# A change to a kernel

A Trainium2 kernel in raw Bass. Each change is traced through the code before it is run; then its result is given, and at the end why.

## The inputs

From the reference program:

~~~python
D_MODEL = 1024
BATCH = 1
SEQ = 256
DEPTH = 2
HEAD_DIM = 64
NORM_EPS = 1e-6
A_HEADS = 8
A_WIDTH = A_HEADS * HEAD_DIM
A_PATTERNS = ((128, 1), (512, 4), (2048, 16))
A_ROT_DIMS = HEAD_DIM // 4
A_ROPE_THETA = 500000.0
B_Q_HEADS = 8
B_KV_HEADS = 2
B_Q_WIDTH = B_Q_HEADS * HEAD_DIM
B_KV_WIDTH = B_KV_HEADS * HEAD_DIM
B_ROPE_THETA = 10000.0
GRID_W = 64
Q_BLOCK = 128
IN_SPLITS = (A_WIDTH, A_WIDTH, A_WIDTH, B_Q_WIDTH, B_KV_WIDTH, B_KV_WIDTH, D_MODEL, D_MODEL)
IN_COLS = sum(IN_SPLITS)
IN_OFFSETS = tuple(int(v) for v in np.cumsum(IN_SPLITS)[:-1])
N_EXPERTS = 32
N_GROUPS = 4
EXPERTS_PER_GROUP = N_EXPERTS // N_GROUPS
TOP_K = 2
D_FF_EXPERT = D_MODEL // 2
MOE_BLOCK = 256
kernel_name = "hybrid_dilated_gqa_grouped_moe_block"
_drawn_inputs = setup_inputs
def setup_inputs(seed: int = 0) -> dict:
    key = jax.random.key(seed)
    ks = jax.random.split(key, 18)
    def nrm(k, shape, scale):
        return jax.random.normal(k, shape, jnp.float32) * scale
    return {
        "x": nrm(ks[0], (BATCH, SEQ, D_MODEL), 1.0),
        "c": nrm(ks[1], (BATCH, D_MODEL), 1.0),
        "w_ada": nrm(ks[2], (DEPTH, D_MODEL, 6 * D_MODEL), 0.5 * D_MODEL ** -0.5),
        "b_ada": nrm(ks[3], (DEPTH, 6 * D_MODEL), 0.02),
        "g_mix": 1.0 + nrm(ks[4], (DEPTH, D_MODEL), 0.02),
        "w_in": nrm(ks[5], (DEPTH, D_MODEL, IN_COLS), D_MODEL ** -0.5),
        "qn_a": 1.0 + nrm(ks[6], (DEPTH, HEAD_DIM), 0.02),
        "kn_a": 1.0 + nrm(ks[7], (DEPTH, HEAD_DIM), 0.02),
        "qn_b": 1.0 + nrm(ks[8], (DEPTH, HEAD_DIM), 0.02),
        "kn_b": 1.0 + nrm(ks[9], (DEPTH, HEAD_DIM), 0.02),
        "w_pa": nrm(ks[10], (DEPTH, A_WIDTH, D_MODEL), A_WIDTH ** -0.5),
        "w_pb": nrm(ks[11], (DEPTH, B_Q_WIDTH, D_MODEL), B_Q_WIDTH ** -0.5),
        "w_out": nrm(ks[12], (DEPTH, D_MODEL, D_MODEL), D_MODEL ** -0.5),
        "g_ffn": 1.0 + nrm(ks[13], (DEPTH, D_MODEL), 0.02),
        "w_router": nrm(ks[14], (D_MODEL, N_EXPERTS), D_MODEL ** -0.5),
        "w_gate": nrm(ks[15], (DEPTH, N_EXPERTS, D_MODEL, D_FF_EXPERT), D_MODEL ** -0.5),
        "w_up": nrm(ks[16], (DEPTH, N_EXPERTS, D_MODEL, D_FF_EXPERT), D_MODEL ** -0.5),
        "w_down": nrm(ks[17], (DEPTH, N_EXPERTS, D_FF_EXPERT, D_MODEL), D_FF_EXPERT ** -0.5),
    }
def setup_inputs(seed=0):
    import zlib
    import numpy as np
    out = dict(_drawn_inputs(seed))
    spreads = {}
    factors = {'g_mix': 5.549, 'qn_a': 8.0, 'kn_a': 5.848, 'qn_b': 8.0, 'kn_b': 5.854}
    for name, (base, spread) in spreads.items():
        noise = np.random.default_rng([zlib.crc32(name.encode()), seed]).standard_normal(out[name].shape)
        drawn = base * np.exp(spread * noise) if base else spread * noise
        out[name] = jnp.asarray(drawn.astype(out[name].dtype))
    for name, factor in factors.items():
        out[name] = (out[name] * factor).astype(out[name].dtype)
    return out
~~~

## The kernel

This version passes the check below. Parts that the changes do not touch are left out, as marked.

~~~python
from contextlib import ExitStack
import numpy as np
import concourse.bass as bass
from concourse import mybir
ALU = mybir.AluOpType
ACT = mybir.ActivationFunctionType
AX = mybir.AxisListType
F32 = mybir.dt.float32
I32 = mybir.dt.int32
P = 128
D = 1024
T = 256
DEPTH = 2
DC = D // P
TT = T // P
E = 64
HA = 8
KVB = 2
NH = 2 * HA
AW = HA * E
IN_COLS = 3 * AW + AW + 2 * KVB * E + 2 * D
NE = 32
NG = 4
EG = NE // NG
FF = D // 2
FC = FF // P
W = 64
NBLK = T // W
SLOTS = 2 * T
SPAD = SLOTS + W
EPS = 1e-6
QSCALE = E ** -0.5
MASKED = -1e37
RSQRT_MAGIC = 1597463007.0
SCRATCH = 512
WARM = (30, 12, 42, 14)
RING = 6
RW = 4096
C_ID, C_ONE, C_UP, C_MASK = 0, 128, 256, 384
C_COSA, C_SINA = 896, 928
C_COSB, C_SINB = 960, 1088
C_IOTA, C_DESC = 1216, 1728
NCONST = 1736
def constants():
    k = np.zeros((P, NCONST), np.float32)
    k[:, C_ID:C_ID + P] = np.eye(P)
    k[:, C_ONE:C_ONE + P] = 1.0
    k[:, C_UP:C_UP + P] = np.triu(np.ones((P, P)), 1)
    t = np.arange(T)
    gap = np.abs(t[:, None] - t[None, :])
    count = (gap <= 64).astype(int) + (gap % 4 == 0) + (gap % 16 == 0)
    mask = np.where(count > 0, np.log(np.maximum(count, 1)) / QSCALE, MASKED)
    def rotary(pos, half, theta):
        freq = np.float32(theta) ** (-np.arange(half, dtype=np.float32) / np.float32(half))
        ang = (pos.astype(np.float32)[:, None] * freq.astype(np.float32)).astype(np.float32).astype(np.float64)
        cos, sin = np.cos(ang), np.sin(ang)
        return np.concatenate([cos, cos], 1), np.concatenate([-sin, sin], 1)
    ca, sa = rotary(t, 8, 500000.0)
    cr, sr = rotary(t // 64, 16, 10000.0)
    cc, sc = rotary(t % 64, 16, 10000.0)
    cb, sb = np.concatenate([cr, cc], 1), np.concatenate([sr, sc], 1)
    for n in range(TT):
        rows = slice(n * P, (n + 1) * P)
        k[:, C_MASK + n * T:C_MASK + (n + 1) * T] = mask[rows]
        k[:, C_COSA + n * 16:C_COSA + (n + 1) * 16] = ca[rows]
# ... lines 66 to 71 left out
ADA = [(l, jp, cp) for l in range(DEPTH) for jp in range(3) for cp in range(4)]
Z_KINDS = ["qa", "ka", "kb", "qb", "va"]
ZN = [(k, t) for k in Z_KINDS for t in range(TT)]
QN = [(k, t) for k in ("qa", "ka", "kb", "qb") for t in range(TT)]
ADA_BATCHES = len(ADA) // 4
Z_COLS = {"qa": (0, 512), "ka": (512, 512), "va": (1024, 512), "qb": (1536, 512), "kb": (2048, 256)}
GATE_COL = IN_COLS - 2 * D
AFTER_Z = {0: range(4, 8), 1: range(16, 20)}
IN_HEADS = {0: range(8, 16), 1: range(20, 24)}
BATCHES = {0: range(1, 4), 1: range(4, 6)}
def z_filler(l, n):
    return [AFTER_Z[l][n - 1]] if n else []
def filler(l, h):
    return [("gate", h)] + ([("ada", IN_HEADS[l][h // 2])] if h % 2 and h // 2 < len(IN_HEADS[l]) else [])
def next_item(l, h):
    heads = range(3) if h < 0 else [h + 3]
    return [f[1] for i in heads if i < NH for f in filler(l, i) if f[0] == "ada"]
def weight_items():
    items = [("ada", n) for n in range(4)]
    for l in range(DEPTH):
        for n, k in enumerate(Z_KINDS):
            items += [("z", l, k)] + [("ada", a) for a in z_filler(l, n)]
        for h in range(NH):
            for f in filler(l, h):
                if f[0] == "ada":
                    items.append(f)
                elif f[1] % 4 == 0:
                    items.append(("gate", l, f[1] // 4))
        items += [("pa", l), ("pb", l), ("out", l, 0), ("out", l, 1)]
        for e in range(NE + 1):
            items += [(w, l, e) for w in ("wg", "wu") if e < NE and e != 2]
            items += [("wd", l, e - 1)] if e else []
    return items
def rows_taken(l, h):
    if h < 0:
        return [BATCHES[l][0]]
    return [f[1] // 4 for f in filler(l, h) if f[0] == "ada" and f[1] % 4 == 3]
def psum_groups():
    g = [("XT", q) for q in range(4)]
    for l in range(DEPTH):
        g += [("MS", l, 0), ("RB", l, 0)]
        if l == 0:
            g.append(("AC",))
        for n, k in enumerate(Z_KINDS):
            g += [("Z", l, k, t) for t in range(TT)]
            if n:
                g += [("QT", l, Z_KINDS[n - 1], t) for t in range(TT)]
        for h in range(NH + 1):
            if h < NH:
                g.append(("S", l, h))
            if h >= 1:
                g.append(("PT", l, h - 1))
            if h < NH:
                for f in filler(l, h):
                    if f[0] == "gate" and f[1] % 2 == 0:
                        g.append(("G", l, f[1] // 2))
            if h >= 2 and (h - 2) % 4 == 0:
                g.append(("O", l, (h - 2) // 4))
        for n in ("PA", "PB", "OUT"):
            g += [(n, l, q) for q in range(4)]
        g += [("MS", l, 1), ("RB", l, 1)]
        g += [("RT", l)] + [("H2", l, q) for q in range(4)]
        g += [("CNT", l), ("POS", l), ("START", l)]
        g += [("XS", l, c) for c in range(DC)] + [("WT", l, q) for q in range(2)]
# ... lines 136 to 139 left out
NBANK = 7
def plan_banks():
    place, before, owner, full = {}, {}, [None] * NBANK, [0] * NBANK
    n = 0
    for g in psum_groups():
        if g[0] == "MOE":
            before[g] = [o for o in owner if o is not None]
            for b in range(NBANK):
                owner[b] = g
# ... lines 149 to 152 left out
        else:
            b = n % (NBANK - 1)
            n += 1
        before[g] = [owner[b]] if owner[b] is not None else []
        full[b] += 1
        place[g] = (b, full[b])
        owner[b] = g
    return place, before
def build(nc, x, c, w_ada, b_ada, g_mix, w_in, qn_a, kn_a, qn_b, kn_b, w_pa, w_pb, w_out, g_ffn,
          w_router, w_gate, w_up, w_down, const, out, overflow_at=W):
    place, before = plan_banks()
    items = weight_items()
    index = {it: n for n, it in enumerate(items)}
    ctx = ExitStack()
    with ctx:
        def sb(name, shape, dt=F32):
            return ctx.enter_context(nc.sbuf_tensor(name, shape, dt))
        def sem(name):
            return ctx.enter_context(nc.semaphore(name))
        ring = sb("ring", [P, RING, RW])
        third_up = sb("third_up", [P, RW])
        xT = sb("xT", [P, DC, T])
        hT = sb("hT", [P, DC, T])
        con = sb("con", [P, NCONST])
        g_sb = sb("g_sb", [P, 2, DEPTH, DC])
        qk_gain = sb("qk_gain", [P, 4, DEPTH, E])
        b_sb = sb("b_sb", [P, DEPTH, 6, DC])
        wr_sb = sb("wr_sb", [P, DC + 3, NE])
        c_sb = sb("c_sb", [P, DC])
        cond = sb("cond", [P, DC])
        cond32 = sb("cond32", [P, DC, 32])
        adarow = sb("adarow", [P, 512])
        modraw = sb("modraw", [P, DEPTH, 6, DC])
        mod = sb("mod", [P, DEPTH, 6, DC])
        mscale = sb("mscale", [P, DEPTH, 2, DC])
        ghalf = sb("ghalf", [P, DEPTH, DC])
        nw = sb("nw", [P, 4, 8])
        rstd = sb("rstd", [P, 8])
        diag = sb("diag", [P, TT, P])
        ccol = sb("ccol", [NE, P])
        tables = [sb(f"table{l}", [1, NBLK * NE + 1], I32) for l in range(DEPTH)]
        mx = sb("mx", [P, 2, TT])
        nmax = sb("nmax", [P, 2, TT])
        den = sb("den", [P, 2, TT])
        rden = sb("rden", [P, 2, TT])
        WORK = 19712
        work = sb("work", [P, WORK])
        at = [0]
        def part(n):
            a = work[:, at[0]:at[0] + n]
            at[0] += n
            assert at[0] <= WORK
            return a
        va = part(TT * AW).rearrange("p (t n) -> p t n", t=TT)
        vb = part(TT * KVB * E).rearrange("p (t n) -> p t n", t=TT)
        qT = {k: part(4 * T).rearrange("p (c t) -> p c t", c=4) for k in ("qa", "qb")}
        kz = part(12 * T).rearrange("p (c u t) -> p c u t", c=6, u=2)
        kT = {"ka": kz[:, 0:4], "kb": kz[:, 4:6]}
        zsq = part(2 * AW).rearrange("p (b n) -> p b n", b=2)
        zraw = part(2 * AW).rearrange("p (b n) -> p b n", b=2)
        zq = part(2 * AW).rearrange("p (b n) -> p b n", b=2)
        ztmp = part(2 * AW).rearrange("p (b n) -> p b n", b=2)
        gth = part(2 * DC * T).rearrange("p (b c t) -> p b c t", b=2, c=DC)
        yT = part(2 * 4 * T).rearrange("p (b c t) -> p b c t", b=2, c=4)
        sm = part(2 * TT * T).rearrange("p (b t n) -> p b t n", b=2, t=TT)
        pr = part(2 * TT * T).rearrange("p (b t n) -> p b t n", b=2, t=TT)
        pT = part(2 * TT * T).rearrange("p (b t n) -> p b t n", b=2, t=TT)
        third_gate = work[:, 5120:5120 + RW]
        at[0] = 0
        xs = part(DC * SPAD).rearrange("p (c s) -> p c s", c=DC)
        ys = part(DC * SPAD).rearrange("p (c s) -> p c s", c=DC)
        sel_s = part(TT * SLOTS).rearrange("p (t s) -> p t s", t=TT)
        sel_w = part(TT * SLOTS).rearrange("p (t s) -> p t s", t=TT)
        sel_t = part(TT * SLOTS).rearrange("p (t s) -> p t s", t=TT)
        h2_flat = part(TT * D)
        h2 = h2_flat.rearrange("p (t c n) -> p t c n", t=TT, c=DC)
        wT = part(4 * T).rearrange("p (s t) -> p s t", s=4)
        xblk = part(2 * DC * W).rearrange("p (b c s) -> p b c s", b=2, c=DC)
        th = h2_flat[:, 0:512].rearrange("p (b n) -> p b n", b=2)
        sw = h2_flat[:, 512:1024].rearrange("p (b n) -> p b n", b=2)
        hs = h2_flat[:, 1024:1536].rearrange("p (b n) -> p b n", b=2)
        hx = h2_flat[:, 1536:2048].rearrange("p (b n) -> p b n", b=2)
        yb = sel_s.rearrange("p t s -> p (t s)").rearrange("p (b n) -> p b n", b=2)
        rt = part(24 * TT * NE).rearrange("p (r n) -> p r n", r=24)
        yd = work[:, 0:4 * D].rearrange("p (s d) -> p s d", s=4)
        xin = work[:, 0:TT * D].rearrange("p (t d) -> p t d", t=TT)
        fin = work[:, 4096:4096 + TT * D].rearrange("p (t n c) -> p t n c", t=TT, c=DC)
        ident = con[:, C_ID:C_ID + P]
        ones = con[:, C_ONE:C_ONE + P]
        upper = con[:, C_UP:C_UP + P]
        iota = con[:, C_IOTA:C_IOTA + SLOTS]
        desc = con[:, C_DESC:C_DESC + EG]
        bank = [ctx.enter_context(nc.psum_tensor(f"bank{b}", [P, 512], F32)) for b in range(8)]
        ada_ps = bank[7]
        def ps(g):
            return bank[place[g][0]]
        landed = [sem(f"weights_landed{s}") for s in range(RING)]
        s_third = [sem("third_gate_landed"), sem("third_up_landed")]
        full = [sem(f"bank_full{b}") for b in range(NBANK)]
        s_in = [sem(f"input_landed{n}") for n in range(12)]
        s_xT = sem("xT_chunk_ready")
        s_cexp = sem("cond_tanh")
        s_cond = sem("cond_ready")
        s_ada = sem("ada_item_used")
        s_c32 = sem("cond_copies_ready")
        s_asc = sem("ada_item_scaled")
        s_asum = sem("ada_item_summed")
        s_arow = sem("ada_rows_copied")
        s_acol = sem("ada_columns_landed")
        s_kz = sem("key_zeros_ready")
        s_wz = sem("router_zeros_ready")
        s_mod = sem("mod_ready")
        s_sq = sem("squares_ready")
        s_ms = sem("mean_square_taken")
        s_diag = sem("rstd_diag_ready")
        s_hn = sem("h_normed")
        s_h = sem("h_ready")
        s_z = sem("z_copied")
        s_zq = sem("qk_roped")
        s_qT = sem("qkT_ready")
        s_smx = sem("scores_masked")
        s_nm = sem("neg_max_ready")
        s_exp = sem("probs_ready")
        s_pv = sem("values_done")
        s_pT = sem("probsT_ready")
        s_pn = sem("probs_normalised")
        s_yT = sem("branchT_quad_ready")
        s_g = sem("gate_tanh_ready")
        s_ma = sem("branch_a_gated")
# ... lines 282 to 320 left out
        XC = [s_xsa, s_xsv]
        def released(g):
# ... lines 323 to 352 left out
            if k == "RT":
                return [(s_rexp, l + 1)]
            if k == "H2":
                return [(s_h2, 4 * l + r[1] + 1)]
            if k == "CNT":
# ... lines 358 to 372 left out
        def bank_wait(pe, g):
            for o in before[g]:
                for s, v in released(o):
                    pe.wait_ge(s, v)
        def full_wait(eng, g):
            b, v = place[g]
            eng.wait_ge(full[b], v)
        def full_inc(ins, g):
            ins.then_inc(full[place[g][0]], 1)
        def used(it):
# ... lines 383 to 385 left out
            l = it[1]
            if k in ("wg", "wu", "wd"):
                return {"wg": s_gd, "wu": s_ud, "wd": s_yd}[k], NE * l + it[2] + 1
            if k == "out" and it[2] == 0:
                return s_out0, l + 1
            g = {"z": lambda: ("Z", l, it[2], TT - 1), "gate": lambda: ("G", l, 2 * it[2] + 1),
                 "pa": lambda: ("PA", l, 3), "pb": lambda: ("PB", l, 3), "out": lambda: ("OUT", l, 3)}[k]()
            b, v = place[g]
            return full[b], v
        def slot_of(it):
            return index[it] % RING
        def weights_wait(eng, it):
            n = index[it]
            eng.wait_ge(landed[n % RING], 16 * (n // RING + 1))
        def ada_rows(n):
            return ring[:, slot_of(("ada", n)), :].rearrange("p (c n) -> p c n", c=2)
        def rows_8p(w):
            return w.rearrange("(p c) n -> p c n", p=P)
        def rows_128c(w):
            return w.rearrange("(c p) n -> p c n", p=P)
        def expert_src(k, l, e):
            w = {"wg": w_gate, "wu": w_up, "wd": w_down}[k][l]
            w = w[e] if isinstance(e, int) else w[bass.ds(e, 1)].rearrange("a r n -> (a r) n")
            return rows_128c(w) if k == "wd" else rows_8p(w)
        def load(eng, it):
# ... lines 411 to 413 left out
            if k == "ada":
                l, jp, cp = ADA[it[1]]
                src = rows_8p(w_ada[l])[:, 2 * cp:2 * cp + 2, 2 * jp * D:2 * (jp + 1) * D]
                dst = buf.rearrange("p (c n) -> p c n", c=2)
            elif k == "z":
                a, n = Z_COLS[it[2]]
                src = rows_8p(w_in[it[1]])[:, :, a:a + n]
                dst = buf[:, 0:DC * n].rearrange("p (c n) -> p c n", c=DC)
            elif k == "gate":
                a = GATE_COL + it[2] * 512
                src = rows_8p(w_in[it[1]])[:, :, a:a + 512]
                dst = buf.rearrange("p (c n) -> p c n", c=DC)
            elif k in ("pa", "pb"):
                src = rows_128c((w_pa if k == "pa" else w_pb)[it[1]])
                dst = buf.rearrange("p (c n) -> p c n", c=4)
            elif k == "out":
                src = rows_128c(w_out[it[1]])[:, 4 * it[2]:4 * it[2] + 4, :]
                dst = buf.rearrange("p (c n) -> p c n", c=4)
            else:
                src = expert_src(*it)
                dst = buf.rearrange("p (c n) -> p c n", c=4 if k == "wd" else DC)
            eng.dma_start(dst, src).then_inc(landed[s], 16)
        small = [
            (xin[:, :, :], x[0].rearrange("(t p) d -> p t d", p=P)),
# ... lines 438 to 440 left out
            (g_sb[:, 0], g_mix.rearrange("l (p c) -> p l c", p=P)),
            (g_sb[:, 1], g_ffn.rearrange("l (p c) -> p l c", p=P)),
            (con[:, C_MASK:NCONST], const[:, C_MASK:NCONST]),
            (qk_gain[:, 0], qn_a.partition_broadcast(P)),
            (qk_gain[:, 1], kn_a.partition_broadcast(P)),
            (qk_gain[:, 2], qn_b.partition_broadcast(P)),
            (qk_gain[:, 3], kn_b.partition_broadcast(P)),
            (wr_sb[:, 0:DC, :], w_router.rearrange("(p c) e -> p c e", p=P)),
        ]
        IN_X, IN_CON, IN_C, IN_B, IN_G, IN_TAB, IN_QK, IN_WR = 0, 1, 2, 3, 4, 6, 7, 11
        block = ctx.enter_context(nc.Block())
        @block.sync
        def _(sp):
            def stream(n):
                if n >= RING:
                    sp.wait_ge(*used(items[n - RING]))
                load(sp, items[n])
            for n in range(IN_TAB):
                sp.dma_start(*small[n]).then_inc(s_in[n], 16)
            n = 0
            for l in range(DEPTH):
                first = index[("wg", l, 0)]
                while n < first + 6:
                    stream(n)
                    n += 1
                full_wait(sp, ("S", l, NH - 1))
                sp.dma_start(third_gate.rearrange("p (c n) -> p c n", c=DC), expert_src("wg", l, 2)).then_inc(s_third[0], 16)
                if l:
                    sp.wait_ge(s_ud, NE * (l - 1) + 3)
                sp.dma_start(third_up.rearrange("p (c n) -> p c n", c=DC), expert_src("wu", l, 2)).then_inc(s_third[1], 16)
                first += 6
                while n < first + 6:
                    stream(n)
                    n += 1
                with sp.Fori(2, NE // 2 - 1) as i:
                    for j in range(6):
                        k, _, e0 = items[first + j]
                        e0 -= 2
                        sp.wait_ge(used((k, l, e0))[0], i * 2 + (NE * l + e0 - 1))
                        s = (first + j) % RING
                        sp.dma_start(ring[:, s, :].rearrange("p (c n) -> p c n", c=4 if k == "wd" else DC),
                                     expert_src(k, l, i * 2 + e0)).then_inc(landed[s], 16)
                n = first + 6 * (NE // 2 - 2)
                while n <= index[("wd", l, NE - 1)]:
                    stream(n)
                    n += 1
                sp.wait_ge(s_tab, l + 1)
                count = sp.value_load(tables[l][0:1, NBLK * NE:NBLK * NE + 1], min_val=0, max_val=T)
                with sp.If(count > overflow_at):
                    f = fb[l]
                    with sp.Fori(0, NE) as e:
                        sp.wait_ge(f["down"], e * NBLK + 1)
                        for j, k in enumerate(("wg", "wu", "wd")):
                            sp.dma_start(ring[:, j, :].rearrange("p (c n) -> p c n", c=4 if k == "wd" else DC),
                                         expert_src(k, l, e)).then_inc(f["landed"], 16)
                    sp.wait_ge(f["down"], NE * NBLK + 1)
            sp.wait_ge(s_out, 16 * TT)
        @block.gpsimd
        def _(pool):
            pool.memset(wr_sb[:, DC:DC + 3, :], 0.0).then_inc(s_wz, 1)
            for l in range(DEPTH):
# ... lines 502 to 514 left out
                def tokens(e, j, steady):
                    if steady:
                        pool.wait_ge(s_ud, e + (NE * l - 1))
                    first = pool.value_load(tables[l][0:1, bass.ds(e, 1)] if steady else tables[l][0:1, e:e + 1],
                                            min_val=0, max_val=SLOTS)
                    pool.tensor_copy(xblk[:, j], xs[:, :, bass.ds(first, W)]).then_inc(s_xb, 1)
# ... lines 521 to 534 left out
        def _(act):
            for n, (dst, src) in enumerate(small):
                if n >= IN_TAB:
                    act.dma_start(dst, src).then_inc(s_in[n], 16)
            act.wait_ge(s_in[IN_C], 16)
            act.activation(cond[:, :], c_sb[:, :], ACT.Tanh, scale=0.5).then_inc(s_cexp, 1)
# ... lines 541 to 544 left out
            def ada_columns(b):
                l, jp = ADA[4 * b][:2]
                act.wait_ge(s_arow, b + 1)
                for q in range(4):
                    act.dma_start(modraw[64 * (q % 2):64 * (q % 2) + 64, l, 2 * jp + q // 2, :],
                                  adarow[32 * q:32 * q + 1, :].rearrange("a (p c) -> a p c", c=DC)).then_inc(s_acol, 16)
            def ada_scale(n):
                cp = ADA[n][2]
                weights_wait(act, ("ada", n))
                act.wait_ge(s_cond, 1)
                wt = ada_rows(n)
                act.activation(wt[:, 0, :], wt[:, 0, :], ACT.Copy, scale=cond[:, 2 * cp:2 * cp + 1]).then_inc(s_asc, 1)
            def squares(l, w):
                for cc in range(DC):
                    if w:
                        act.wait_ge(s_x1, 8 * l + cc + 1)
                    elif l:
                        act.wait_ge(s_x2, 8 * (l - 1) + cc + 1)
                    elif cc == 0:
                        act.wait_ge(s_xT, 4)
                    act.activation(hT[:, cc, :], xT[:, cc, :], ACT.Square).then_inc(s_sq, 1)
            def modulate(l, w):
                act.wait_ge(s_mod, 3 * l + 2 * w + 1)
                for cc in range(DC):
                    act.wait_ge(s_hn, DC * (2 * l + w) + cc + 1)
                    act.activation(hT[:, cc, :], hT[:, cc, :], ACT.Identity, bias=mod[:, l, 3 * w, cc:cc + 1],
                                   scale=mscale[:, l, w, cc:cc + 1]).then_inc(s_h, 1)
            def z_out(l, n):
# ... lines 573 to 586 left out
            def qT_out(l, k, t):
                g = ("QT", l, k, t)
                n = 2 if k == "kb" else 4
                full_wait(act, g)
                src = ps(g)[:, 0:n * P].rearrange("p (c t) -> p c t", c=n)
                cols = slice(t * P, (t + 1) * P)
                if k in ("qa", "qb"):
                    act.activation(qT[k][:, :, cols], src, ACT.Copy).then_inc(s_qT, 1)
                else:
                    act.wait_ge(s_kz, l + 1)
                    act.activation(kT[k][0:64, :, 0, cols], src[0:64], ACT.Copy)
                    act.activation(kT[k][64:128, :, 1, cols], src[64:128], ACT.Copy).then_inc(s_qT, 1)
            def exps(l, h):
                b = h % 2
                act.wait_ge(s_nm, NH * l + h + 1)
                if h >= 2:
                    full_wait(act, ("PT", l, h - 2))
                for t in range(TT):
                    src = sm[:, b, t, :] if h < HA else ps(("S", l, h))[:, t * T:(t + 1) * T]
                    ins = act.activation(pr[:, b, t, :], src, ACT.Exp, bias=nmax[:, b, t:t + 1], scale=QSCALE,
                                         accum_out=den[:, b, t:t + 1])
                ins.then_inc(s_exp, 1)
            def pT_out(l, h):
                g = ("PT", l, h)
                full_wait(act, g)
                if h >= 2 and (h - 2) % 4 >= 2:
                    full_wait(act, ("O", l, (h - 2) // 4))
                elif h >= 2:
                    act.wait_ge(s_pv, 4 * l + (h - 2) // 4 + 1)
                act.activation(pT[:, h % 2], ps(g)[:, :].rearrange("p (s t) -> p s t", s=TT), ACT.Copy).then_inc(s_pT, 1)
            def gates(l, p):
                g = ("G", l, p)
                full_wait(act, g)
                act.activation(gth[:, p // 4, 2 * (p % 4):2 * (p % 4) + 2, :],
                               ps(g)[:, :].rearrange("p (c t) -> p c t", c=2), ACT.Tanh, scale=0.5).then_inc(s_g, 1)
            def yT_out(l, q):
                g = ("O", l, q)
                full_wait(act, g)
                act.activation(yT[:, q // 2, 2 * (q % 2):2 * (q % 2) + 2, :],
                               ps(g)[:, :].rearrange("p (c t) -> p c t", c=2), ACT.Copy).then_inc(s_yT, 1)
            for l in range(DEPTH):
# ... lines 628 to 640 left out
                for h in range(NH + 1):
# ... lines 642 to 645 left out
                    if h < NH:
                        for f in filler(l, h):
                            if f[0] == "gate" and f[1] % 2 == 1:
                                gates(l, f[1] // 2)
                    for a in next_item(l, h):
                        ada_scale(a)
                    for b in rows_taken(l, h - 1):
                        ada_columns(b)
                    if h >= 4 and h % 4 == 0:
                        yT_out(l, h // 4 - 1)
                squares(l, 1)
# ... lines 657 to 662 left out
                for q in range(4):
                    g = ("H2", l, q)
                    full_wait(act, g)
                    act.activation(h2[:, q // 2, 4 * (q % 2):4 * (q % 2) + 4, :],
# ... lines 667 to 677 left out
                def tanh_gate(e, j, s_done, s_tanh):
                    act.wait_ge(s_done, e + 1)
                    act.activation(th[:, j], bank[j][:, 0:256], ACT.Tanh, scale=0.5).then_inc(s_tanh, 1)
                def hidden_T(e, j, s_done, s_ready):
                    act.wait_ge(s_done, e + 1)
                    act.activation(hx[:, j], bank[2 + j][:, 0:256], ACT.Copy).then_inc(s_ready, 1)
                def store(row, e, j, s_done, s_stored, bias=0):
                    first = act.value_load(row, min_val=0, max_val=SLOTS)
                    act.wait_ge(s_done, e + 1)
                    act.wait_ge(s_stored, e + bias)
                    act.activation(ys[:, :, bass.ds(first, W)].rearrange("p (j u) s -> p u j s", j=2),
                                   bank[6 + j][:, :].rearrange("p (u j s) -> p u j s", u=4, j=2),
                                   ACT.Copy).then_inc(s_stored, 1)
                def row(e):
                    return tables[l][0:1, e:e + 1] if isinstance(e, int) else tables[l][0:1, bass.ds(e, 1)]
                def step(e, j):
                    n = e + NE * l
                    if not isinstance(e, int) or e < NE:
                        tanh_gate(n, j, s_ud, s_th)
                    if not isinstance(e, int) or e >= 2:
                        store(row(e - 2), n - 2, j, s_yt, s_ys)
                    if not isinstance(e, int) or e < NE:
                        hidden_T(n, j, s_hd, s_hx)
# ... lines 701 to 734 left out
        def _(dve):
            steps = [0]
            def link(ins):
                steps[0] += 1
                ins.then_inc(s_link, 1)
                dve.wait_ge(s_link, steps[0])
            def inv_sqrt(n):
                v, y, nh, t = nw[:, 0, 0:n], rstd[:, 0:n], nw[:, 1, 0:n], nw[:, 2, 0:n]
                link(dve.tensor_scalar(t.bitcast(I32), v.bitcast(I32), 1, None, ALU.logical_shift_right))
                link(dve.tensor_scalar(y.bitcast(I32), t.bitcast(I32), -1.0, RSQRT_MAGIC, ALU.mult, ALU.add))
                dve.tensor_scalar(nh, v, -0.5, None, ALU.mult)
                for _ in range(3):
                    link(dve.tensor_tensor(t, y, y, ALU.mult))
                    link(dve.tensor_tensor(t, t, nh, ALU.mult))
                    link(dve.scalar_tensor_tensor(y, t, 1.5, y, ALU.add, ALU.mult))
# ... lines 750 to 755 left out
            def take_rows(b):
                dve.wait_ge(s_ada, 4 * (b + 1))
                if b >= 2:
                    dve.wait_ge(s_acol, 64 * (b - 1))
                if b == 1:
                    full_wait(dve, ("AC",))
                dve.tensor_copy(adarow[:, :], ada_ps[:, :]).then_inc(s_arow, 1)
            def ada_sum(n):
                cp = ADA[n][2]
                weights_wait(dve, ("ada", n))
                dve.wait_ge(s_asc, n - 3)
                wt = ada_rows(n)
                dve.scalar_tensor_tensor(wt[:, 0, :], wt[:, 1, :], cond[:, 2 * cp + 1:2 * cp + 2], wt[:, 0, :],
                                         ALU.mult, ALU.add).then_inc(s_asum, 1)
# ... lines 770 to 788 left out
            def norm(l, w):
# ... lines 790 to 800 left out
                for cc in range(DC):
                    dve.tensor_tensor(hT[:, cc, :], xT[:, cc, :], ps(g)[:, 0:T], ALU.mult).then_inc(s_hn, 1)
                if w == 0 and l == 0:
                    take_rows(0)
# ... lines 805 to 868 left out
            def normalise(l, h):
                b = h % 2
                dve.wait_ge(s_exp, NH * l + h + 1)
                link(dve.reciprocal(rden[:, b, :], den[:, b, :]))
                for t in range(TT):
                    ins = dve.tensor_scalar(pr[:, b, t, :], pr[:, b, t, :], rden[:, b, t:t + 1], None, ALU.mult)
                ins.then_inc(s_pn, 1)
# ... lines 876 to 893 left out
            def residual(l, name, gate, s):
                for cc in range(DC):
                    g = (name, l, cc // 2)
                    full_wait(dve, g)
                    dve.scalar_tensor_tensor(xT[:, cc, :], ps(g)[:, (cc % 2) * T:(cc % 2 + 1) * T], gate[:, cc:cc + 1],
                                             xT[:, cc, :], ALU.mult, ALU.add).then_inc(s, 1)
            def route(l):
# ... lines 901 to 914 left out
                d = desc.unsqueeze(1).to_broadcast([P, TT * NG, EG])
                def first_max(src, best, onehot):
                    link(dve.tensor_reduce(col(best), tg(src), AX.X, ALU.max))
                    link(dve.tensor_tensor(tg(4), tg(src), bc(best), ALU.is_equal))
                    link(dve.tensor_tensor(tg(4), tg(4), d, ALU.mult))
                    link(dve.tensor_reduce(col(5), tg(4), AX.X, ALU.max))
                    link(dve.tensor_tensor(tg(onehot), tg(4), bc(5), ALU.is_equal))
# ... lines 922 to 966 left out
            def swish(e, j, s_tanh, s_swish, s_hid):
                dve.wait_ge(s_tanh, e + 1)
                dve.scalar_tensor_tensor(sw[:, j], th[:, j], 1.0, bank[j][:, 0:256], ALU.add, ALU.mult).then_inc(s_swish, 1)
                dve.wait_ge(s_swish, e + 1)
                dve.scalar_tensor_tensor(hs[:, j], sw[:, j], 0.5, bank[j][:, 256:512], ALU.mult, ALU.mult).then_inc(s_hid, 1)
            def result(e, j, s_done, s_copied):
                dve.wait_ge(s_done, e + 1)
                dve.tensor_copy(yb[:, j], bank[4 + j][:, :]).then_inc(s_copied, 1)
# ... lines 975 to 1032 left out
        def _(pe):
            order = iter(psum_groups())
            def begin(g):
                assert next(order) == g, g
                bank_wait(pe, g)
# ... lines 1038 to 1046 left out
            def keep_clock(l, n):
                for _ in range(n):
                    pe.transpose(bank[NBANK - 1][:, 0:P], ident, ident)
            def norm(l, w):
                g = ("MS", l, w)
                begin(g)
                for cc in range(DC):
                    pe.wait_ge(s_sq, 8 * (2 * l + w) + cc + 1)
                    for t in range(TT):
                        ins = pe.matmul(ps(g)[:, t * P:(t + 1) * P], hT[:, cc, t * P:(t + 1) * P], ones,
                                        start=(cc == 0 and t == 0), stop=(cc == DC - 1), skip_group_check=True)
                full_inc(ins, g)
                keep_clock(l, WARM[0])
# ... lines 1060 to 1066 left out
            def ada(n):
                l, jp, cp = ADA[n]
                if n % 4 == 0 and n:
                    pe.wait_ge(s_arow, n // 4)
                if n == 0:
                    pe.wait_ge(s_c32, 1)
                weights_wait(pe, ("ada", n))
                wt = ada_rows(n)
                if n >= 4:
                    pe.wait_ge(s_asum, n - 3)
                    for q in range(4):
                        ins = pe.matmul(ada_ps[32 * q:32 * q + 32, :], ones[:, 0:32], wt[:, 0, q * 512:(q + 1) * 512],
                                        start=(cp == 0), stop=(cp == 3), skip_group_check=True)
                    ins.then_inc(s_ada, 1)
                    return
                for k in range(2):
                    for q in range(4):
                        ins = pe.matmul(ada_ps[32 * q:32 * q + 32, :], cond32[:, 2 * cp + k, :],
                                        wt[:, k, q * 512:(q + 1) * 512], start=(cp == 0 and k == 0),
                                        stop=(cp == 3 and k == 1), skip_group_check=True)
                ins.then_inc(s_ada, 1)
            def z(l, k):
                it = ("z", l, k)
                n = Z_COLS[k][1]
                wt = ring[:, slot_of(it), 0:DC * n].rearrange("p (c n) -> p c n", c=DC)
                for t in range(TT):
                    g = ("Z", l, k, t)
# ... lines 1094 to 1096 left out
                    for cc in range(DC):
                        if t == 0 and k == Z_KINDS[0]:
                            pe.wait_ge(s_h, 16 * l + cc + 1)
                        ins = pe.matmul(ps(g)[:, 0:n], hT[:, cc, t * P:(t + 1) * P], wt[:, cc, :],
                                        start=(cc == 0), stop=(cc == DC - 1))
                    full_inc(ins, g)
            def qk_T(l, k, t):
                q = 8 * l + QN.index((k, t))
                g = ("QT", l, k, t)
                begin(g)
                pe.wait_ge(s_zq, q + 1)
                for n in range(2 if k == "kb" else 4):
                    ins = pe.transpose(ps(g)[:, n * P:(n + 1) * P], zq[:, q % 2, n * P:(n + 1) * P], ident)
                full_inc(ins, g)
            def scores(l, h):
                g = ("S", l, h)
                begin(g)
                if h < HA:
                    pe.wait_ge(s_qT, 8 * l + 4)
                    q, k = qT["qa"][:, h // 2], kT["ka"][:, h // 2, h % 2]
                else:
                    pe.wait_ge(s_qT, 8 * l + 8)
                    q, k = qT["qb"][:, (h - HA) // 2], kT["kb"][:, (h - HA) // 4, h % 2]
                for t in range(TT):
                    ins = pe.matmul(ps(g)[:, t * T:(t + 1) * T], q[:, t * P:(t + 1) * P], k, start=True, stop=True)
                full_inc(ins, g)
            def probs_T(l, h):
                g = ("PT", l, h)
                begin(g)
                pe.wait_ge(s_pn, NH * l + h + 1)
                for s in range(TT):
                    for t in range(TT):
                        ins = pe.transpose(ps(g)[:, (s * TT + t) * P:(s * TT + t + 1) * P],
                                           pr[:, h % 2, t, s * P:(s + 1) * P], ident)
                full_inc(ins, g)
            def values(l, pair):
# ... lines 1133 to 1140 left out
                for s in range(TT):
                    for u in range(2):
                        h = 2 * pair + u
                        v = va[:, s, h * E:(h + 1) * E] if h < HA else vb[:, s, (h - HA) // 4 * E:((h - HA) // 4 + 1) * E]
                        ins = pe.matmul(ps(g)[64 * u:64 * u + 64, (pair % 2) * T:(pair % 2 + 1) * T], v, pT[:, u, s, :],
                                        start=(pair % 2 == 0 and s == 0), stop=(s == TT - 1), skip_group_check=True)
                if pair % 2:
                    full_inc(ins, g)
                else:
                    ins.then_inc(s_pv, 1)
            def gate(l, m):
                it = ("gate", l, m // 4)
                wt = ring[:, slot_of(it), :].rearrange("p (c n) -> p c n", c=DC)
                g = ("G", l, m // 2)
                if m % 2 == 0:
# ... lines 1156 to 1158 left out
                for cc in range(DC):
                    ins = pe.matmul(ps(g)[:, (m % 2) * T:(m % 2 + 1) * T], wt[:, cc, (m % 4) * P:(m % 4 + 1) * P],
                                    hT[:, cc, :], start=(cc == 0), stop=(cc == DC - 1))
                if m % 2:
                    full_inc(ins, g)
            def project(l, name, it, br):
                wt = ring[:, slot_of(it), :].rearrange("p (c n) -> p c n", c=4)
                for q in range(4):
                    g = (name, l, q)
# ... lines 1168 to 1171 left out
                    for u in range(2):
                        m = 2 * q + u
                        for k in range(4):
                            ins = pe.matmul(ps(g)[:, u * T:(u + 1) * T], wt[:, k, m * P:(m + 1) * P], yT[:, br, k, :],
                                            start=(k == 0), stop=(k == 3))
                    full_inc(ins, g)
            def project_out(l):
                for half in range(2):
                    it = ("out", l, half)
                    weights_wait(pe, it)
                    wt = ring[:, slot_of(it), :].rearrange("p (c n) -> p c n", c=4)
                    for q in range(4):
                        g = ("OUT", l, q)
                        if half == 0:
                            begin(g)
                        for u in range(2):
                            cc = 2 * q + u
                            for k in range(4):
                                if q == 0 and u == 0 and k % 2 == 0:
                                    pe.wait_ge(s_m, 4 * l + (4 * half + k) // 2 + 1)
                                ins = pe.matmul(ps(g)[:, u * T:(u + 1) * T], wt[:, k, cc:D:DC], gth[:, 0, 4 * half + k, :],
                                                start=(half == 0 and u == 0 and k == 0), stop=(half == 1 and k == 3),
                                                skip_group_check=True)
                        if half == 1:
                            full_inc(ins, g)
                    if half == 0:
                        ins.then_inc(s_out0, 1)
            def route(l):
# ... lines 1200 to 1203 left out
                for t in range(TT):
                    for cc in range(DC):
                        if t == 0:
                            pe.wait_ge(s_h, 16 * l + DC + cc + 1)
                        ins = pe.matmul(ps(g)[:, t * P:(t + 1) * P], hT[:, cc, t * P:(t + 1) * P], wr_sb[:, cc:cc + 4, :],
                                        start=(cc == 0), stop=(cc == DC - 1))
                full_inc(ins, g)
                for q in range(4):
                    g = ("H2", l, q)
                    begin(g)
                    for n in range(4):
                        t, cc = q // 2, 4 * (q % 2) + n
                        ins = pe.transpose(ps(g)[:, n * P:(n + 1) * P], hT[:, cc, t * P:(t + 1) * P], ident)
                    full_inc(ins, g)
                sel = rt[:, 15, :]
# ... lines 1219 to 1231 left out
                ins = pe.matmul(ps(g)[:, 0:2 * NE], ccol[:, :], upper[0:NE, 0:NE].unsqueeze(1).to_broadcast([NE, 2, NE]),
                                start=False, stop=True, skip_group_check=True)
                full_inc(ins, g)
                g = ("START", l)
                begin(g)
                for t in range(TT):
                    pe.matmul(ps(g)[:, NE:2 * NE], ones, sel[:, t * NE:(t + 1) * NE], start=(t == 0), stop=(t == TT - 1))
                ins = pe.matmul(ps(g)[:, 0:NE], ccol[:, :], upper[0:NE, 0:NE], start=True, stop=True)
                full_inc(ins, g)
                keep_clock(l, WARM[3])
                for cc in range(DC):
                    g = ("XS", l, cc)
                    begin(g)
                    if cc == 0:
                        pe.wait_ge(s_h2, 4 * l + 4)
                    for t in range(TT):
                        if cc == 0:
                            pe.wait_ge(s_S, TT * l + t + 1)
                        ins = pe.matmul(ps(g)[:, :], h2[:, t, cc, :], sel_s[:, t], start=(t == 0), stop=(t == TT - 1))
                    full_inc(ins, g)
                for q in range(2):
                    g = ("WT", l, q)
                    begin(g)
                    if q == 0:
                        pe.wait_ge(s_Wm, TT * (l + 1))
                    for n in range(4):
                        s, t = 2 * q + n // TT, n % TT
                        ins = pe.transpose(ps(g)[:, n * P:(n + 1) * P], sel_w[:, t, s * P:(s + 1) * P], ident)
                    full_inc(ins, g)
            def gate_up(g, wt, dst, xb, s):
                wv = wt.rearrange("p (c n) -> p c n", c=DC)
                for cc in range(DC):
                    for half in range(2):
                        ins = pe.matmul(dst[64 * half:64 * half + 64, g * 256:g * 256 + 256], xb[:, cc, :],
                                        wv[:, cc, half * 256:half * 256 + 256],
                                        start=(cc == 0 and g == 0), stop=(cc == DC - 1), skip_group_check=True)
                if s is not None:
                    ins.then_inc(s, 1)
            def hidden_T(j, s):
                for v in range(2):
                    ins = pe.transpose(bank[2 + j][:, v * P:(v + 1) * P], hs[:, j, v * P:(v + 1) * P], ident)
                ins.then_inc(s, 1)
            def down(wt, j, s):
                wv = wt.rearrange("p (c n) -> p c n", c=FC)
                for half in range(2):
                    for v in range(2):
                        for out_half in range(2):
                            m = 2 * half + v
                            ins = pe.matmul(bank[4 + j][64 * out_half:64 * out_half + 64, :],
                                            hx[:, j, v * P + 64 * half:v * P + 64 * half + 64],
                                            wv[:, m, out_half * 512:out_half * 512 + 512],
                                            start=(m == 0), stop=(m == FC - 1), skip_group_check=True)
                ins.then_inc(s, 1)
            def result_T(j, s):
                for u in range(4):
                    ins = pe.transpose(bank[6 + j][:, u * P:(u + 1) * P], yb[:, j, u * P:(u + 1) * P], ident)
                ins.then_inc(s, 1)
            def expert(l, i, j):
                e = i * 2 + j
                n = e + NE * l
                known = isinstance(i, int)
                def weights(k, e, i, j):
                    if known and e == 2 and k != "wd":
                        pe.wait_ge(s_third[k == "wu"], 16 * (l + 1))
                        return third_up[:, :] if k == "wu" else third_gate
                    it = index[(k, l, e if known else 4 + j - (k == "wd"))]
                    pe.wait_ge(landed[it % RING], (0 if known else (i - 2) * 16) + 16 * (it // RING + 1))
                    return ring[:, it % RING, :]
                if not known or e < NE:
                    pe.wait_ge(s_xb, n + 1)
                    for g in range(2):
                        gate_up(g, weights(("wg", "wu")[g], e, i, j), bank[j], xblk[:, j], (s_gd, s_ud)[g])
                if not known or e >= 2:
                    pe.wait_ge(s_yc, n - 1)
                    if not known or e >= 4:
                        pe.wait_ge(s_ys, n - 3)
                    result_T(j, s_yt)
                if not known or 1 <= e <= NE:
                    pe.wait_ge(s_hx, n)
                    down(weights("wd", e - 1, i, j), 1 - j, s_yd)
                if not known or e < NE:
                    pe.wait_ge(s_hb, n + 1)
                    hidden_T(j, s_hd)
            def experts(l):
                begin(("MOE", l))
                pe.wait_ge(s_arow, (4, ADA_BATCHES)[l])
                for e in range(4):
                    expert(l, e // 2, e % 2)
                with pe.Fori(2, NE // 2) as i:
                    for j in range(2):
                        expert(l, i, j)
                for e in (NE, NE + 1):
                    expert(l, e // 2, e % 2)
                count = pe.value_load(tables[l][0:1, NBLK * NE:NBLK * NE + 1], min_val=0, max_val=T)
                with pe.If(count > overflow_at):
                    f = fb[l]
# ... lines 1328 to 1374 left out
            for cc in range(DC):
                for half in range(2):
                    ins = pe.matmul(ps(g)[64 * half:64 * half + 64, 2 * cc:2 * cc + 2], adarow[:, cc:512:DC],
                                    ident[:, 32 * half:P:64], start=True, stop=True, skip_group_check=True)
            full_inc(ins, g)
            for l in range(DEPTH):
# ... lines 1381 to 1389 left out
                for h in range(NH + 1):
# ... lines 1391 to 1394 left out
                    if h < NH:
                        for f in filler(l, h):
                            if f[0] == "gate":
                                gate(l, f[1])
                            else:
                                ada(f[1])
                    if h >= 2 and h % 2 == 0:
                        values(l, h // 2 - 1)
                project(l, "PA", ("pa", l), 0)
# ... lines 1404 to 1418 left out
_INS = ["x", "c", "w_ada", "b_ada", "g_mix", "w_in", "qn_a", "kn_a", "qn_b", "kn_b", "w_pa", "w_pb", "w_out",
        "g_ffn", "w_router", "w_gate", "w_up", "w_down"]
def kernel(**inputs):
    import concourse.bacc as _bacc
    from concourse.bass_utils import run_bass_kernel_spmd as _run
    nc = _bacc.Bacc("TRN2", target_bir_lowering=False, num_devices=1,
                    dynamic_dma_scratch_size=SCRATCH)
    arrays, args = {}, []
    given = [(name, np.ascontiguousarray(inputs[name])) for name in _INS] + [("const", constants())]
    for name, a in given:
        arrays[f"in_{name}_dram"] = a
        args.append(nc.dram_tensor(f"in_{name}_dram", a.shape, mybir.dt.from_np(a.dtype), kind="ExternalInput").ap())
    args.append(nc.dram_tensor("out_0_dram", (1, T, D), F32, kind="ExternalOutput").ap())
# ... lines 1432 to 1435 left out
~~~

## The check

Each version is built for the chip and then run in the instruction-level simulator with its race detector on. The run must end, and the outputs must be finite and agree with the reference within bounds. A version can fail by a data race, a semaphore race, a deadlock, NaN or inf, wrong values, a read of memory that it has not written, or a refusal by the build. The simulator fills memory that was never written with NaN and refuses most reads of bytes that still belong to an earlier tile.

## Change 1, to the kernel above

~~~diff
--- before.py
+++ after.py
@@ -99,7 +99,7 @@
                     items.append(("gate", l, f[1] // 4))
         items += [("pa", l), ("pb", l), ("out", l, 0), ("out", l, 1)]
         for e in range(NE + 1):
-            items += [(w, l, e) for w in ("wg", "wu") if e < NE and e != 2]
+            items += [(w, l, e) for w in ("wg", "wu") if e < NE and (w, e) not in (("wg", 2), ("wu", 2), ("wg", 3))]
             items += [("wd", l, e - 1)] if e else []
     return items
 def rows_taken(l, h):
@@ -195,7 +195,7 @@
         nmax = sb("nmax", [P, 2, TT])
         den = sb("den", [P, 2, TT])
         rden = sb("rden", [P, 2, TT])
-        WORK = 19712
+        WORK = 19968
         work = sb("work", [P, WORK])
         at = [0]
         def part(n):
@@ -234,6 +234,8 @@
         hx = h2_flat[:, 1536:2048].rearrange("p (b n) -> p b n", b=2)
         yb = sel_s.rearrange("p t s -> p (t s)").rearrange("p (b n) -> p b n", b=2)
         rt = part(24 * TT * NE).rearrange("p (r n) -> p r n", r=24)
+        fourth_gate = [hT[:, :, :].rearrange("p c t -> p (c t)").rearrange("p (c n) -> p c n", c=DC // 2),
+                       part(RW // 2).rearrange("p (c n) -> p c n", c=DC // 2)]
         yd = work[:, 0:4 * D].rearrange("p (s d) -> p s d", s=4)
         xin = work[:, 0:TT * D].rearrange("p (t d) -> p t d", t=TT)
         fin = work[:, 4096:4096 + TT * D].rearrange("p (t n c) -> p t n c", t=TT, c=DC)
@@ -248,6 +250,7 @@
             return bank[place[g][0]]
         landed = [sem(f"weights_landed{s}") for s in range(RING)]
         s_third = [sem("third_gate_landed"), sem("third_up_landed")]
+        s_fourth = sem("fourth_gate_landed")
         full = [sem(f"bank_full{b}") for b in range(NBANK)]
         s_in = [sem(f"input_landed{n}") for n in range(12)]
         s_xT = sem("xT_chunk_ready")
@@ -468,6 +471,10 @@
                 if l:
                     sp.wait_ge(s_ud, NE * (l - 1) + 3)
                 sp.dma_start(third_up.rearrange("p (c n) -> p c n", c=DC), expert_src("wu", l, 2)).then_inc(s_third[1], 16)
+                full_wait(sp, ("H2", l, 3))
+                src = expert_src("wg", l, 3)
+                for half in range(2):
+                    sp.dma_start(fourth_gate[half], src[:, half * DC // 2:(half + 1) * DC // 2, :]).then_inc(s_fourth, 16)
                 first += 6
                 while n < first + 6:
                     stream(n)
@@ -1259,11 +1266,14 @@
                         ins = pe.transpose(ps(g)[:, n * P:(n + 1) * P], sel_w[:, t, s * P:(s + 1) * P], ident)
                     full_inc(ins, g)
             def gate_up(g, wt, dst, xb, s):
-                wv = wt.rearrange("p (c n) -> p c n", c=DC)
+                if isinstance(wt, list):
+                    chunk = lambda cc: wt[cc // 4][:, cc % 4, :]
+                else:
+                    chunk = lambda cc: wt[:, cc * FF:(cc + 1) * FF]
                 for cc in range(DC):
                     for half in range(2):
                         ins = pe.matmul(dst[64 * half:64 * half + 64, g * 256:g * 256 + 256], xb[:, cc, :],
-                                        wv[:, cc, half * 256:half * 256 + 256],
+                                        chunk(cc)[:, half * 256:half * 256 + 256],
                                         start=(cc == 0 and g == 0), stop=(cc == DC - 1), skip_group_check=True)
                 if s is not None:
                     ins.then_inc(s, 1)
@@ -1294,6 +1304,9 @@
                     if known and e == 2 and k != "wd":
                         pe.wait_ge(s_third[k == "wu"], 16 * (l + 1))
                         return third_up[:, :] if k == "wu" else third_gate
+                    if known and e == 3 and k == "wg":
+                        pe.wait_ge(s_fourth, 32 * (l + 1))
+                        return fourth_gate
                     it = index[(k, l, e if known else 4 + j - (k == "wd"))]
                     pe.wait_ge(landed[it % RING], (0 if known else (i - 2) * 16) + 16 * (it // RING + 1))
                     return ring[:, it % RING, :]
~~~

### Trace

1. The diff, hunk by hunk.
 - `weight_items`: `("wg", l, 3)` leaves the stream, so later ring indices move down by one per layer.
 - `WORK` 19712 to 19968.
 - `fourth_gate`: a list of two [128, 4, 512] views, one over `hT`, one a new `part(2048)` after `rt`.
 - `s_fourth`: a new semaphore.
 - SP: a wait on `full` of `("H2", l, 3)`, then two DMAs of +16 on `s_fourth`.
 - `gate_up`: chunk picked from a list or by flat slice.
 - `weights`: known e == 3 with "wg" waits `32 * (l + 1)` and returns the list.

2. Do the ring indices still follow the loops? Relative to the base, the items are now 0 wg0, 1 wu0, 2 wg1, 3 wu1, 4 wd0, 5 wd1, 6 wu3, 7 wd2, 8 wg4, 9 wu4, 10 wd3, 11 wg5, 12 wu5, 13 wd4, 14 wg6, 15 wu6, 16 wd5, 17 wg7. SP streams 0..5, then 6..11. The loop template is items 6..11, with `e0` after the subtraction 1, 0, 2, 2, 1, 3. At i=2 it loads wu5, wd4, wg6, wu6, wd5, wg7, which are items 12..17. At i=8 it loads wu17, wd16, wg18, wu18, wd17, wg19, items 48..53. At i=14 it loads wu29, wd28, wg30, wu30, wd29, wg31, items 84..89. Then `n = first + 6 * 14`, relative 90, streams wu31, wd30, wd31 as 90..92. The list has 96 - 3 = 93 items, so nothing is skipped or doubled.

3. Do the reuse waits name the right occupant? In the loop each item at distance 6 is the same kind, two experts earlier. The prologue uses `used(items[n - RING])`: wu3 after wg0, wd2 after wu0, wg4 after wg1, wu4 after wu1, wd3 after wd0, wg5 after wd1. All match.

4. Does PE wait for the right landing? In its loop `it` is wg4 (8) or wg5 (11), wu4 (9) or wu5 (12), wd3 (10) or wd4 (13). Each trip moves two experts, six items, one more turn of the same slot, so `(i - 2) * 16` is right. At i=15, e=31: wg31 is 11 + 78 = 89, wu31 is 12 + 78 = 90, wd30 is 13 + 78 = 91. The tail asks wd31 by name, 92. Layer 1 shifts base consistently because both sides use `index`.

5. Can the new SP wait block its own condition? Before it, SP has issued items through wd1. H2 of layer l needs RT, `hT` and the OUT projections, whose weights come earlier in `items`. PE needs nothing later than wd1 to reach H2. Experts 0 and 1 use 0..4, and PE meets wu3 only at e=3, after items 0..3 freed their slots. Item 11 waits on `down(1)`, run at e=2, which needs third weights and wd1 only. No cycle appears.

6. Who still uses `hT` when the DMA writes it? The DVE norm writes lead to ACT through `s_hn`; ACT's modulate leads to PE through `s_h`, waited for all eight chunks in `route`. PE then reads `hT` in RT and in the four H2 groups; `full_inc(ins, g)` for q=3 sits on the last transpose. The Trainium skill's TensorE page states that matmuls complete in program order, so that increment covers earlier PE reads too, the gate and norm reads included. The XS matmuls that follow read `h2`, not `hT`. The next writer is ACT's `squares(1, 0)`. ACT has already passed `act.wait_ge(s_done, e + 1)` on `s_ud` for expert 3, after the gate matmuls on PE. Ordered both ways.

7. What lies under the second half? MoE offsets: xs 4608, ys 9216, three sels 12288, h2 14336, wT 15360, xblk 16384, rt 17920; the new part spans 17920..19968. In the mixer layout sm ends at 17664, pr at 18688, pT at 19712, so it covers most of pr and all pT. Last pr users: ACT exp, then DVE normalise, then PE through `s_pn`. Last pT user: PE `values`, whose wait lies in a left-out part. Both PE reads precede H2 on PE, and the DMA waits for H2's completion. Layer 1's exps write pr long after ACT's `s_ud` waits of layer 0. `fin` ends at 6144 and `yd` at 4096, both clear. No printed MoE view reaches past 17920.

8. Is the shared `s_fourth` a trap? Two DMAs in flight add to 32, and PE waits for all 32, so no partial count can satisfy it. For layer 1 the wait is 64; its DMAs start only after H2(1,3), which PE reaches after its layer 0 wait. The skill's DMA page warns about smaller targets with a shared semaphore; this target is the full sum.

9. Are shapes and data right? `half * DC // 2` gives 0 and 4, `(half + 1) * DC // 2` gives 4 and 8. Source [128, 4, 512] meets each destination. `wt[cc // 4][:, cc % 4, :]` takes chunk cc; xblk chunk cc uses the same (p c) split. The flat slice `cc * FF` equals the former rearrange. `half * 256` slices a [128, 256] moving operand in SBUF, legal for TensorE. Both bytes regions are written under the DMA before PE's wait. The fallback's calls of `gate_up` are left out.

10. Space, bytes per partition. ring 98304, third_up 16384, xT and hT 16384, con 6944: 138016. g_sb 128, qk_gain 2048, b_sb 384, wr_sb 1408, c_sb and cond 64, cond32 1024, adarow 2048, modraw and mod 768: 145888. mscale 128, ghalf 64, nw 128, rstd 32, diag 1024, ccol 512: 147776. Tables 1032, four small 64: 148872. work 79872: 228744. With `SCRATCH` 512 it is 229256 against 224 KiB = 229376, 120 bytes free. Rounding each tensor to 32 bytes adds 2 * 28 + 4 * 16 = 120, an exact fit. The margin is thin, and hidden builder allocations cannot be counted here; the printed tensors fit.

11. Weighing. No ordering, counting or addressing fault survives. The riskiest new access is the DMA over `hT` and the pr/pT bytes, closed by `full_wait(sp, ("H2", l, 3))` ahead of it and by the `s_ud` waits on ACT behind it. The remaining doubt is the 120 bytes of SBUF, where a refusal would come first of all. The forecast is a pass.

Verdict before the run: it passes the check (chance of passing: 77 in 100).

### Result

The version was refused by the build.

~~~text
AssertionError: ran out of SBUF while allocating tensor work (dt.float32[128, 19968]); need 79872B, have 79728B (base=149616, top=229344)
  line 1445, in kernel: build(nc, *args)
  line 199, in build: work = sb("work", [P, WORK])
  line 169, in sb: return ctx.enter_context(nc.sbuf_tensor(name, shape, dt))
~~~

## Trying a fix

The build stops at `work`, before anything runs. `WORK = 19968` needs 79872 bytes per partition; between base 149616 and top 229344 there are 79728, so 144 are missing. The former 19712 words needed 78848 and left 880 spare; the change adds 1024. Step 10 flagged the thin margin but computed an exact fit; the builder's base and top decide. The MoE parts end at 17920 and the new part takes 2048 words, so lowering `WORK` would trip `part`'s assert. At least 144 bytes must come from outside `work`. `ccol` takes 512, while the printed reads of `cond32`, 1024 bytes, are only those of `ada` for n below 4, at the start. `ccol` can be a view of its first four rows, which leaves the fourth gate's placement alone.

~~~diff
--- before.py
+++ after.py
@@ -190,5 +190,5 @@
         rstd = sb("rstd", [P, 8])
         diag = sb("diag", [P, TT, P])
-        ccol = sb("ccol", [NE, P])
+        ccol = cond32[0:NE, 0:4, :].rearrange("p c n -> p (c n)")
         tables = [sb(f"table{l}", [1, NBLK * NE + 1], I32) for l in range(DEPTH)]
         mx = sb("mx", [P, 2, TT])
~~~

Base falls by 512 to 149104, so 80240 bytes stand against 79872 needed, 368 spare. The view has the same [32, 128] shape with contiguous rows. PE reads `cond32` in `ada` before it issues `("CNT", 0)`, and the left-out write of `ccol` likely waits for that group's `full`, so the overlay is ordered. The risks are a left-out later use of `cond32`, or a fault of the fourth gate that the refusal hid. Steps 2 to 8 hold, so a pass is likely. Chance of passing: 85 in 100.

The patched version passed the check.

The run confirms that `work` fits with `ccol` laid over `cond32`, and that the fourth gate works as placed (not run on a chip). This cures the space fault; it gives up only `ccol`'s own storage. "must come from outside `work`" is too strong: moving half of `fourth_gate`, or sharing bytes inside `work`, could serve too. The order of `ccol`'s write was a guess at left-out lines; the check found no race. The 368 spare bytes were not printed.

## Why change 1 failed

The rule is the builder's, as its message gives it: a tensor must fit between base and top, and neither figure follows from the printed tensors alone. Before the change the smaller `WORK` left more than enough room. The printed tensors and `SCRATCH` come to 149384 bytes, so the base holds 232 more, and the top is 32 below 224 KiB (229376). These 264 bytes turn step 10's 120 spare bytes into the shortfall. What they hold is not printed.

On a chip. The build refuses this version, so no program exists and nothing reaches a chip.

The trace in hindsight. Step 10 went wrong. Its sum of 229256 bytes with scratch is right. It then found "an exact fit" under its own rounding to 32 bytes, admitted that "hidden builder allocations cannot be counted here", and still concluded "the printed tensors fit". That assumed that tensors and `SCRATCH` are all that occupies a partition and that the top is the full 224 KiB.

The rounding model also falls short of the base: it reaches only 149504 with scratch, against 149616. The exact 264 bytes could not be summed from the printed lines. What those lines did show is a growth of 1024 bytes ending with at most 120 free, and none after rounding. That made refusal the leading risk, met before any instruction runs; step 11 named it but ranked it as a remaining doubt.

The ring counts of steps 2 to 4 and the orderings of steps 5 to 8 hold, and the patched version, which keeps them all, passed the check.

To carry over. When a change adds or enlarges an SBUF tensor in a nearly full kernel, total the bytes per partition with the scratch, and treat a remainder of about a hundred bytes as a likely refusal, since the builder here held 264 bytes beyond the named tensors and `SCRATCH`.
